# A change to a kernel

A Trainium2 kernel in raw Bass. Each change is traced through the code before it is run; then its result is given, and at the end why.

## The inputs

From the reference program:

~~~python
D_MODEL = 1024
BATCH = 1
SEQ = 512
DEPTH = 1
CHUNK = 64
Q_BLOCK = 128
SB_HEADS = 8
SB_HEAD_DIM = 64
DA_HEADS = 4
DA_HEAD_DIM = 64
SB_WIDTH = SB_HEADS * SB_HEAD_DIM
DA_WIDTH = DA_HEADS * 2 * DA_HEAD_DIM
IN_WIDTH = 3 * SB_WIDTH + 3 * DA_WIDTH
N_BRANCH = 2
ROPE_THETA = 500000.0
ROPE_DIM = DA_HEAD_DIM // 4
D_FF = ((8 * D_MODEL // 3 + 255) // 256) * 256
EPS = 1e-6
NEG_INF = -1e30
DEPTH_2 = 2
N_A_LAYERS = DEPTH_2 // 2
N_B_LAYERS = DEPTH_2 - N_A_LAYERS
CONV_WIDTH = 31
FOX_HEADS = 16
FOX_HEAD_DIM = D_MODEL // FOX_HEADS
MEM_LEN = 256
MEM_HEADS = 4
MEM_HEAD_DIM = D_MODEL // MEM_HEADS
D_FF_2 = 4 * D_MODEL
RMS_EPS = 1e-6
LN_EPS = 1e-5
_drawn_inputs = setup_inputs
def setup_inputs(seed=0):
    out = dict(first_inputs(seed))
    for name, value in second_inputs(seed + 1).items():
        if name != "x":
            out[name + "_2"] = value
    return out
def setup_inputs(seed=0):
    import zlib
    import numpy as np
    out = dict(_drawn_inputs(seed))
    spreads = {}
    factors = {'g_mix': 2.729,
     'g_q': 4.988,
     'g_k': 6.311,
     'lam_q1': 8.0,
     'lam_k2': 3.271,
     'g_sub': 5.567,
     'b_gate': 8.0,
     'g_ffn': 4.05,
     'norm_mix_g_2': 4.217,
     'norm_mem_g_2': 8.0,
     'norm_memsrc_g_2': 8.0,
     'conv_pw1_b_2': 8.0,
     'conv_dw_b_2': 5.806,
     'conv_ln_g_2': 3.746,
     'conv_ln_b_2': 8.0,
     'conv_pw2_b_2': 3.119,
     'kv_norm_g_2': 7.291,
     'norm_ff_g_2': 3.988}
    for name, (base, spread) in spreads.items():
        noise = np.random.default_rng([zlib.crc32(name.encode()), seed]).standard_normal(out[name].shape)
        drawn = base * np.exp(spread * noise) if base else spread * noise
        out[name] = __import__('jax').numpy.asarray(drawn.astype(out[name].dtype))
    for name, factor in factors.items():
        out[name] = (out[name] * factor).astype(out[name].dtype)
    return out
~~~

## The kernel

This version passes the check below. Parts that the changes do not touch are left out, as marked.

~~~python
from contextlib import ExitStack
import numpy as np
import concourse.bass as bass
from concourse import mybir
P = 128
T = 512
D = 1024
KD = D // P
QB = T // P
MEM = 256
MB = MEM // P
FF1 = 2816
# ... lines 13 to 15 left out
PAIRS = SBW // P
FOX_PAIRS = D // P
FOX_HEADS = 16
MEM_HEADS = 4
TAPS = 31
PE_TAPS = 5
# ... lines 22 to 28 stand in the diff
LAMBDA_INIT = 0.2
F32 = mybir.dt.float32
F32R = mybir.dt.float32r
BF16 = mybir.dt.bfloat16
U16 = mybir.dt.uint16
# ... lines 34 to 40 left out
COL = {}
# ... lines 42 to 47 left out
VEC_COLS = 4 * P
def bfloat16_bits(a):
    return (np.ascontiguousarray(a, np.float32).view(np.uint32) >> 16).astype(np.uint16)
def shape_constants():
# ... lines 52 to 59 left out
    before = (row < col).astype(np.float32)
    half_mean = (row // 64 == col // 64).astype(np.float32) / 64
    turn = np.zeros((P, P), np.float32)
    for base in (0, 64):
# ... lines 64 to 70 left out
    for base in (0, 64):
# ... lines 72 to 84 left out
class Units:
# ... lines 86 to 89 left out
    def take(self):
        self.n += 1
        return self.n - 1
    def count(self, n, each=1):
        if self.turn is None:
            return n * each
        return self.turn * (self.per * each) + n * each
    def loop(self, eng, turns, per):
        assert per % 2 == 0
        return _Loop(self, eng, turns, per)
class _Loop:
    def __init__(self, units, eng, turns, per):
        self.units, self.eng, self.turns, self.per = units, eng, turns, per
# ... lines 103 to 113 left out
TOTAL = 8 * PAIRS + 8 + 8 + 8 + 2 * FF1_TILES + 3 * 8 + 2 * KD + 8 + 2 * (16 + 8 * 2 * FF2_GROUPS) \
# ... lines 115 to 124 left out
def pick(x, i):
    if isinstance(i, int):
        return x[:, i]
    v = x[:, bass.ds(i, 1)]
    if len(v.shape) == 2:
        return v
    names = "abc"[:len(v.shape) - 2]
    return v.rearrange(f"p o {' '.join(names)} -> p (o {names[0]}) {' '.join(names[1:])}")
def span(x, start, size):
    return x[:, start:start + size] if isinstance(start, int) else x[:, bass.ds(start, size)]
def build(nc, A, out, stop=None):
    with ExitStack() as ctx:
# ... lines 137 to 140 left out
        HH = at("h_hi", 16, [P, KD, T], F32R)
        HL = at("h_lo", 32, [P, KD, T], F32R)
        RAW = at("raw", 48, [P, 2, KD, P])
        WH = at("w_hi", 56, [P, 2, KD, P], F32R)
        WL = at("w_lo", 64, [P, 2, KD, P], F32R)
        XN = at("x_rows", 80, [P, QB, D])
# ... lines 147 to 151 left out
        FH = at("f_hi", 80, [P, 8, T], F32R)
        FL = at("f_lo", 96, [P, 8, T], F32R)
        SG = at("f_gate", 112, [P, 2, T])
        F = at("f_full", 116, [P, 2, T])
# ... lines 156 to 205 left out
        RS = at("rs", 180, [P, T])
# ... lines 207 to 228 left out
        ST = at("stats", 199, [P, 64])
# ... lines 230 to 239 left out
        VEC = at("vec", 202.75, [P, VEC_COLS])
        SMALL = at("small", 204.75, [P, 64])
# ... lines 242 to 245 left out
        LAM, GSUB, FGB, EPSC, EPSL = (SMALL[:, i:i + 1] for i in range(5))
        BANKS = [ctx.enter_context(nc.psum_tensor(f"bank{i}", [P, 512], F32)) for i in range(8)]
        GB = BANKS[0:2]
        SBK = BANKS[2:6]
# ... lines 250 to 252 left out
        def sb_block(e, t):
            g, c = SB_IN[t]
            return sb_bank(e, g)[:, c:c + (t + 1) * P]
        def sb_part(x, g):
# ... lines 257 to 262 stand in the diff
            def __getattr__(self, name):
                if name not in self.made:
                    self.made[name] = ctx.enter_context(nc.semaphore(name))
                return self.made[name]
        s = Sems()
        raw_in = [s.raw_in0, s.raw_in1]
        bank_free = [s.bank_free0, s.bank_free1]
# ... lines 270 to 277 left out
        def _(sp):
            U = Units()
            def load(*halves):
                n = U.take()
                if n >= 2:
                    sp.wait_ge(s.w_lo, U.count(n - 1))
                for k0, src in halves:
                    k, c = src.shape[1], src.shape[2]
                    sp.dma_start(RAW[:, n % 2, k0:k0 + k, 0:c], src).then_inc(raw_in[n % 2], 16)
            def unit(w, col, k0=0, nk=KD, width=P):
                h = nk - 4
                c = slice(col, col + width) if isinstance(col, int) else bass.ds(col, width)
                load((0, w[:, k0:k0 + 4, c]), (4, w[:, k0 + 4:k0 + 4 + h, c]))
            def x_rows(half, done):
                for b in range(QB):
                    c = slice(half * T, (half + 1) * T)
                    sp.dma_start(XN[:, b, c], A["x"][0, b * P:(b + 1) * P, c]).then_inc(done, 16)
# ... lines 295 to 309 stand in the diff
            with U.loop(sp, PAIRS, 4) as i:
                heads(i, 3 * SBW, PAIRS)
            with U.loop(sp, 4, 2) as i:
                for j in range(2):
                    unit(w_gate, i * (2 * P) + (8 + j) * P)
# ... lines 315 to 323 left out
            def mem_load(slot, name, layer, m):
                c = slice(m * P, (m + 1) * P) if isinstance(m, int) else bass.ds(m * P, P)
                for k0 in (0, 4):
                    sp.dma_start(MW[slot][:, k0:k0 + 4, :], W[name][layer][:, k0:k0 + 4, c]).then_inc(mw_in[slot], 16)
# ... lines 328 to 385 left out
            for b in range(QB):
                sp.wait_ge(s.y_left, b + 1)
                sp.wait_ge(s.y_right, b + 1)
                sp.dma_start(out[0, b * P:(b + 1) * P, :], YR[:, b, :]).then_inc(s.y_out, 16)
            sp.wait_ge(s.y_out, 16 * QB)
        @block.gpsimd
        def _(pool):
            finals = [KD]
            def squares(x, ready, acc, width=T, done=None, tiles=KD):
# ... lines 395 to 403 left out
                last.then_inc(s.sumsq if done is None else done, 1)
            def last_squares():
                squares(X, lambda k: pool.wait_ge(s.x_final, finals[0] + k + 1), ACC, tiles=KD - 1)
            def x_squares():
                squares(X, lambda k: pool.wait_ge(s.x_final, finals[0] + k + 1), ACC)
# ... lines 409 to 415 stand in the diff
                .then_inc(s.first_in, 16)
            for i, t in enumerate((LATER, BEFORE, HALF_MEAN, TURN)):
                pool.dma_start(t[:], A["first"][:, i * P:(i + 1) * P]).then_inc(s.first_in, 16)
            pool.dma_start(COS[:], A["first"][:, 4 * P:4 * P + T]).then_inc(s.first_in, 16)
            pool.dma_start(SIN[:], A["first"][:, 4 * P + T:4 * P + 2 * T]).then_inc(s.first_in, 16)
            pool.dma_start(NAR[:].bitcast(U16), A["narrow"][:, 0:3 * P].rearrange("p (a b) -> p a b", b=P))\
                .then_inc(s.first_in, 16)
            pool.dma_start(UNSEEN[:].bitcast(U16), A["narrow"][:, 3 * P:4 * P]).then_inc(s.first_in, 16)
            pool.wait_ge(s.first_in, 16 * 13)
            def sb_masks(p):
                for i, (e, t) in enumerate((e, t) for e in range(2) for t in (0, 2, 1, 3)):
# ... lines 427 to 429 left out
                    pool.tensor_tensor(d, d, BEFORE[:], ALU.mult).then_inc(s.sb_spm, 1)
            def da_squares(n):
                for t, x in enumerate((QN, KN)):
                    pool.wait_ge(s.da_staged, n * 3 + (t + 1))
                    pool.tensor_tensor(SQD[:, t, :], x[:], x[:], ALU.mult).then_inc(s.da_sq, 1)
                for t, x in enumerate((QN, KN)):
                    pool.wait_ge(s.da_qn, n * 2 + (t + 1))
                    pool.tensor_tensor(RSD[t][:], x[:], COS[:], ALU.mult).then_inc(s.da_cos, 1)
# ... lines 438 to 442 left out
            pool.dma_start(MROWS[:], A["mem_2"][0].rearrange("(b p) d -> p b d", p=P)).then_inc(s.mem_in, 16)
            squares(MX, lambda k: pool.wait_ge(s.mem_cols, k // 2 + 1), ACCM, MEM, s.mem_sumsq)
            pool.wait_ge(s.mem_rs, 1)
            for k in range(KD):
                pool.tensor_tensor(MX[:, k, :], MX[:, k, :], RSM[:], ALU.mult).then_inc(s.mem_normed, 1)
            x_squares()
            for layer in range(2):
# ... lines 450 to 452 left out
                if layer == 0:
                    pool.dma_start(SEL[:].bitcast(U16), A["heads"].rearrange("p (h m) -> p h m", m=P)).then_inc(s.sel_in, 16)
                    pool.memset(CP[:], 0.0).then_inc(s.cp_zero, 1)
        @block.scalar
        def _(act):
            U = Units()
            norms, tiles = [1], [0]
            def split(v):
                act.wait_ge(raw_in[v % 2], U.count(2 * (v // 2 + 1), 16))
# ... lines 462 to 472 stand in the diff
                    evac(GB[n % 2], bank_free[n % 2])
            def norm(eps=EPSC, dst=None, src=TR):
                if dst is None:
                    act.wait_ge(s.ms, norms[0] + 1)
# ... lines 477 to 484 left out
                act.activation(dst[:], dst[:], ACT.Exp, scale=-0.5).then_inc(done, 1)
            finals = [0]
            def gained(m, gains):
                act.wait_ge(s.x_final, finals[0] + m + 1)
                for g, hi, _ in gains:
                    act.activation(pick(hi, m), pick(X, m), ACT.Identity, scale=span(VEC[:], m + g, 1))\
                        .then_inc(s.xg_hi, 1)
            def last_sums(gains, pieces=None):
                with U.loop(act, 4, 2) as i:
                    for j in range(2):
                        m = i * 2 + j
                        step(lambda bank, free: gained(m, gains), pieces(m) if pieces else ())
                finals[0] += KD
            def first_high(k):
# ... lines 499 to 508 stand in the diff
                act.wait_ge(s.xg_lo, k + 1)
                act.activation(X[:, k, :], X_BANKS[k][:], ACT.Copy).then_inc(s.x_final, 1)
            for k in range(4, 6):
                first_high(k)
            split(1)
            for k in range(6, KD):
# ... lines 515 to 531 stand in the diff
                    act.activation(dst[:].rearrange("p a b -> p (a b)"), src[:], ACT.Copy).then_inc(sem_out, 1)
                return f
            def sb_high(p):
                def oh():
                    act.wait_ge(s.sb_av, p * 2 + 2)
                    act.activation(pick(OAH, p), OB[:], ACT.Copy).then_inc(s.sb_oh, 1)
                return [] if p is None else [oh]
            def sb_constants():
                act.wait_ge(s.first_in, 16 * 13)
                act.activation(MINUS_FROM[:], LATER[:], ACT.Copy).then_inc(s.sb_hi, 1)
                act.activation(MINUS_ONES[:], ONES, ACT.Copy, scale=-1.0).then_inc(s.sb_hi, 1)
            def sb_split(p):
                def f():
                    act.wait_ge(s.sb_staged, p * 3 + 2)
                    if p >= 2:
                        act.wait_ge(s.sb_c, (p - 1) * 8)
                    act.activation(QH[p % 2][:], QN[:], ACT.Copy).then_inc(s.sb_hi, 1)
                    act.activation(KH[p % 2][:], KN[:], ACT.Copy).then_inc(s.sb_hi, 1)
                return f
# ... lines 551 to 564 left out
                    def f():
                        for g in range(3):
                            act.wait_ge(s.sb_spm, p * 8 + (4 * e + g + 2))
                            act.activation(sb_part(SPH[e], g), SP[e][g][:], ACT.Copy).then_inc(s.sb_sh, 1)
# ... lines 569 to 575 left out
            def da_pieces(n, prev):
# ... lines 577 to 583 left out
                def ex(b):
                    def f():
                        w = (b + 1) * P
                        act.wait_ge(s.da_nm, n * 4 + (b + 1))
                        for c, dst in enumerate((P1, P2)):
                            act.activation(dst[:, b % 2, 0:w], SBK[(2 * b + c) % 4][:, 0:w], ACT.Exp, scale=0.125,
                                           bias=ST[:, 8 * b + c:8 * b + c + 1],
                                           accum_out=ST[:, 8 * b + 2 + c:8 * b + 3 + c]).then_inc(s.da_exp, 1)
# ... lines 592 to 598 left out
                def f():
                    w = (b + 1) * P
                    act.wait_ge(s.da_tr, n * 4 + (b + 1))
                    act.activation(PT[:, b % 2, 0:w], TR[:, 0:w], ACT.Copy).then_inc(s.da_pt, 1)
                return f
            def squares(n):
                act.wait_ge(s.da_av, n * 4 + QB)
                for b in range(QB):
                    act.activation(ON[:, b, :], OB[:, b * P:(b + 1) * P], ACT.Square,
                                   accum_out=ST[:, 32 + b:33 + b])
            def root_log():
                act.activation(ST[:, 36:40], ST[:, 32:36], ACT.Ln, scale=1.0 / P, bias=EPSC)
            def root_exp():
                act.activation(ST[:, 40:44], ST[:, 36:40], ACT.Exp, scale=-0.5).then_inc(s.da_ro, 1)
            def da_late(n):
# ... lines 614 to 620 left out
                def oh():
                    act.wait_ge(s.da_g, n + 1)
                    act.activation(pick(OBH, n), DT2[:], ACT.Copy).then_inc(s.da_oh, 1)
                return [] if n is None else [da_pt(n, QB - 1), power, root, oh]
# ... lines 625 to 631 stand in the diff
            group([None] * 4, first[:1] + [sb_high(PAIRS - 1) + first[1]] + first[2:])
            with U.loop(act, PAIRS - 2, 4) as i:
                group([None] * 4, da_pieces(i + 1, i))
            group([None] * 4, da_pieces(PAIRS - 1, PAIRS - 2))
            group([None] * 4, [da_late(PAIRS - 1)[0:2], da_late(PAIRS - 1)[2:], [], []])
            act.wait_ge(s.gates_in, 1)
            with U.loop(act, 4, 2) as i:
                for j in range(2):
# ... lines 640 to 645 left out
                    def merged(bank, free):
                        act.wait_ge(s.mg_f, m + 1)
                        act.activation(pick(MGH, m), pick(GATES, m), ACT.Copy).then_inc(s.mg_hi, 1)
                    step(merged, [act.drain, sigmoids])
# ... lines 650 to 656 left out
            for tiles1 in (8, 8, 6):
                with U.loop(act, tiles1 // 2, 4) as i:
                    for j in range(2):
# ... lines 660 to 662 left out
                        def hidden(bank, free):
                            act.wait_ge(s.ff_full, i * 2 + (done + j + 1))
                            act.activation(pick(FH, i * 2 + j), F[:, j, :], ACT.Copy).then_inc(s.ff_hi, 1)
# ... lines 666 to 677 left out
            def memory_high(m):
                def f():
                    for layer in range(2):
                        act.activation(pick(MN[layer], m), pick(MX, m), ACT.Identity,
                                       scale=span(VEC[:], m + COL["norm_memsrc_g_2"] + KD * layer, 1)).then_inc(s.mn, 1)
# ... lines 683 to 772 left out
            relus = [0]
            def mlp(gains):
                for g in range(FF2_GROUPS):
                    with U.loop(act, 4, 2) as i:
                        for j in range(2):
                            n = relus[0]
                            def hidden(bank, free):
                                act.wait_ge(s.rl_full, i * 2 + (n + j + 1))
                                act.activation(pick(FH, i * 2 + j), F[:, j, :], ACT.Copy).then_inc(s.rl_hi, 1)
# ... lines 782 to 797 left out
            for layer in range(2):
# ... lines 799 to 823 left out
                    def f():
                        act.wait_ge(s.fx_staged, p * 3 + 2)
                        if not isinstance(p, int) or p > 0:
                            act.wait_ge(s.fx_s, p * 8)
                        act.activation(FQH[:], FQN[:], ACT.Copy).then_inc(s.fx_hi, 1)
                        act.activation(FKH[:], FKN[:], ACT.Copy).then_inc(s.fx_hi, 1)
                    return f
                def fox_pieces(p, prev, more=True):
                    def ex(x):
                        def f():
                            w = (x // 2 + 1) * P
                            act.wait_ge(s.fx_nm, p * 8 + (x + 1))
                            act.activation(FP[:, x % 2, 0:w], SBK[x % 4][:, 0:w], ACT.Exp, bias=ST[:, x:x + 1],
                                           accum_out=ST[:, 8 + x:9 + x]).then_inc(s.fx_exp, 1)
                        return f
                    def pt(x):
                        def f():
                            w = (x // 2 + 1) * P
                            act.wait_ge(s.fx_tr, p * 8 + (x + 1))
                            act.activation(FPT[:, x % 2, 0:w], TR[:, 0:w], ACT.Copy).then_inc(s.fx_pt, 1)
# ... lines 844 to 857 left out
            act.activation(ST[:, 40:44], TR[:, 0:QB], ACT.Sqrt, bias=EPSC).then_inc(s.y_rs, 1)
            act.wait_ge(s.y_turned, KD)
            act.wait_ge(s.y_rs, 2)
            for b in range(QB):
                act.activation(YR[:, b, T:D], SBK[b][:], ACT.Copy, scale=ST[:, 44 + b:45 + b]).then_inc(s.y_right, 1)
            assert U.n == TOTAL, (U.n, TOTAL)
        @block.vector
        def _(dve):
            U = Units()
            norms, tiles = [0], [0]
            def split(v):
# ... lines 869 to 884 stand in the diff
                norms[0] += 1
            def scaled(dst, scale=None, done=None, ready=None):
                def f(bank, free):
                    if ready is not None:
                        ready()
                    if scale is None:
                        dve.tensor_tensor(dst, bank[:], RS[:], ALU.mult).then_inc(free, 1)
                    else:
                        dve.scalar_tensor_tensor(out=dst, in0=bank[:], scalar=scale, in1=RS[:], op0=ALU.mult,
                                                 op1=ALU.mult).then_inc(free, 1)
# ... lines 895 to 898 left out
            def gained(m, gains, base):
                n = len(gains)
                for i, (g, hi, lo) in enumerate(gains):
                    dve.wait_ge(s.xg_hi, m * n + (base + i + 1))
                    dve.scalar_tensor_tensor(out=pick(lo, m), in0=pick(X, m), scalar=span(VEC[:], m + g, 1),
                                             in1=pick(hi, m).bitcast(F32), op0=ALU.mult, op1=ALU.subtract)\
                        .then_inc(s.xg_lo, 1)
            def group(evacs, pieces, between=((),) * 4):
                for j, e in enumerate(evacs):
                    step(e, pieces[j] if pieces else (), between[j])
            def first_low(k):
                g = COL["g_mix"] + k
                dve.wait_ge(s.xg_hi, k + 1)
                dve.scalar_tensor_tensor(out=HL[:, k, :], in0=X_BANKS[k][:], scalar=VEC[:, g:g + 1],
                                         in1=HH[:, k, :].bitcast(F32), op0=ALU.mult, op1=ALU.subtract)\
                    .then_inc(s.xg_lo, 1)
            def kept(k):
                dve.tensor_copy(X[:, k, :], X_BANKS[k][:]).then_inc(s.x_final, 1)
# ... lines 917 to 923 stand in the diff
            for k in range(6, KD):
                first_low(k)
# ... lines 926 to 931 stand in the diff
            last.then_inc(s.rs_diag, 1)
# ... lines 933 to 938 stand in the diff
            norms[0] += 1
            def sb_late(p):
                def ol():
                    dve.wait_ge(s.sb_oh, p + 1)
                    dve.tensor_tensor(pick(OAL, p), OB[:], pick(OAH, p).bitcast(F32), ALU.subtract)\
                        .then_inc(s.sb_out, 1)
                return [] if p is None else [ol]
            def sb_rest(p):
                def f():
                    for i, (full, hi, lo) in enumerate(((QN, QH, QL), (KN, KH, KL))):
                        dve.wait_ge(s.sb_hi, p * 2 + (i + 3))
                        dve.tensor_tensor(lo[p % 2][:], full[:], hi[p % 2][:].bitcast(F32), ALU.subtract)\
                            .then_inc(s.sb_cur, 1)
                return f
            def sb_pieces(p, prev, more=True):
                def softplus(e):
                    def f():
                        dve.wait_ge(s.sb_l, p * 2 + (e + 1))
                        for g in range(3):
                            dve.scalar_tensor_tensor(out=SP[e][g][:], in0=sb_bank(e, g), scalar=0.0,
                                                     in1=sb_part(T1[e], g), op0=ALU.max, op1=ALU.add)\
                                .then_inc(s.sb_sp, 1)
                    return f
                def low(e):
                    def f():
                        for g in range(3):
                            dve.wait_ge(s.sb_sh, p * 6 + (3 * e + g + 1))
                            dve.tensor_tensor(SPL[e][g][:], SP[e][g][:], sb_part(SPH[e], g).bitcast(F32),
                                              ALU.subtract).then_inc(s.sb_sl, 1)
# ... lines 968 to 987 left out
            def da_pieces(n, prev):
                def gained(t):
                    def f():
                        x = (QN, KN)[t]
                        g = COL[("g_q", "g_k")[t]]
                        dve.wait_ge(s.da_rs, n * 2 + (t + 1))
                        dve.scalar_tensor_tensor(out=x[:], in0=x[:], scalar=VEC[:, g:g + 1], in1=RSD[t][:],
                                                 op0=ALU.mult, op1=ALU.mult).then_inc(s.da_qn, 1)
                    return f
                def rope(t):
                    def f():
                        dve.wait_ge(s.da_rot, n * 2 + (t + 1))
                        dve.tensor_tensor(DT2[:], SBK[2 + t][:], SIN[:], ALU.mult)
                        dve.drain()
                        dve.wait_ge(s.da_cos, n * 2 + (t + 1))
                        dve.tensor_tensor((Q, K)[t][:], RSD[t][:], DT2[:], ALU.add).then_inc(s.da_cur, 1)
                        dve.drain()
# ... lines 1005 to 1033 left out
            def then(pieces, late):
                p, between = pieces
# ... lines 1036 to 1038 left out
            def staged(qn, kn, vn, sem, turned, scale=None):
                def ready():
                    if turned is not None:
                        dve.wait_ge(*turned)
                return [scaled(qn[:], scale, sem), scaled(kn[:], None, sem), scaled(vn[:], None, sem, ready)]
            def sb_evacs(g, turned):
                return staged(QN, KN, VN, s.sb_staged, turned, 0.125) + [gate(g)]
# ... lines 1046 to 1055 left out
            def lambda_one():
                dve.wait_ge(s.lam_exp, 1)
                dve.tensor_tensor(SMALL[0:1, 14:15], SMALL[0:1, 12:13], SMALL[0:1, 13:14], ALU.subtract)
                dve.drain()
                dve.tensor_scalar(SMALL[0:1, 15:16], SMALL[0:1, 14:15], LAMBDA_INIT, None, ALU.add)\
                    .then_inc(s.lam_one, 1)
# ... lines 1062 to 1068 stand in the diff
            group(da_evacs(1, (s.da_vt, 1)), *then(da_pieces(0, None), sb_late(PAIRS - 1)))
            with U.loop(dve, PAIRS - 2, 4) as i:
                group(da_evacs(i + 2, (s.da_vt, i + 2)), *da_pieces(i + 1, i))
            group([gate(8 + j) for j in range(4)], *da_pieces(PAIRS - 1, PAIRS - 2))
            group([gate(12 + j) for j in range(4)], [[], da_late(PAIRS - 1), [], []])
            dve.drain().then_inc(s.gates_in, 1)
            with U.loop(dve, 4, 2) as i:
                for j in range(2):
                    m = i * 2 + j
                    b2 = SBK[j]
                    def merged(bank, free):
# ... lines 1080 to 1082 left out
                        dve.tensor_tensor(c, c, b2[:], ALU.mult).then_inc(free, 1)
# ... lines 1084 to 1090 left out
            def residual(m, final, bias=None, gains=(), base=0):
                def f(bank, free):
                    x = pick(X, m)
                    if bias is None:
                        dve.tensor_tensor(x, bank[:], x, ALU.add).then_inc(free, 1)
                    else:
                        dve.scalar_tensor_tensor(out=x, in0=bank[:], scalar=span(VEC[:], m + bias, 1), in1=x,
# ... lines 1098 to 1104 stand in the diff
                highs[0] += KD * len(gains)
                if U.n + 8 == TOTAL:
                    for m in range(KD):
                        step(residual(m, final, bias, gains, base))
                        dve.tensor_scalar(YG[:, m, :], X[:, m, :],
                                          VEC[:, COL["final_norm_g_2"] + m:COL["final_norm_g_2"] + m + 1], None,
                                          ALU.mult).then_inc(s.y_gained, 1)
                    return
                with U.loop(dve, 4, 2) as i:
# ... lines 1114 to 1119 stand in the diff
            for tiles1 in (8, 8, 6):
                with U.loop(dve, tiles1 // 2, 4) as i:
                    for j in range(2):
                        def hidden(bank, free):
                            f = F[:, j, :]
                            dve.wait_ge(s.ff_gate, i * 2 + (done + j + 1))
                            dve.tensor_tensor(f, SG[:, j, :], bank[:], ALU.mult).then_inc(free, 1)
                            dve.drain()
                            dve.tensor_tensor(f, f, RS[:], ALU.mult).then_inc(s.ff_full, 1)
                            dve.drain()
                            dve.wait_ge(s.ff_hi, i * 2 + (done + j + 1))
                            dve.tensor_tensor(pick(FL, i * 2 + j), f, pick(FH, i * 2 + j).bitcast(F32),
                                              ALU.subtract).then_inc(s.ff_lo, 1)
# ... lines 1133 to 1177 left out
                    def f():
                        if prev is None:
                            return
                        if j == 0:
                            weights_of(prev)
                        taps(cut[j], cut[j + 1])
# ... lines 1184 to 1221 left out
            def memory_pieces(layer, n):
# ... lines 1223 to 1239 left out
                def ol():
                    for t, bank in enumerate((TR, SBK[3])):
                        dve.wait_ge(s.me_oh, 8 * layer + 2 * n + t + 1)
                        dve.tensor_tensor(OL[:, 2 * n + t, :], bank[:], OH[:, 2 * n + t, :].bitcast(F32),
                                          ALU.subtract).then_inc(s.me_out, 1)
                return [lambda: mx(0), lambda: mx(1), lambda: mx(2), lambda: mx(3), on, ol]
            def memory_attention(layer):
# ... lines 1247 to 1251 left out
                for n in range(3):
                    a = memory_pieces(layer, n)
                    step(q(2 * n + 2), late + a[0:3])
                    step(q(2 * n + 3), a[3:5])
                    late = a[5:]
                for f in late + memory_pieces(layer, 3):
                    f()
# ... lines 1259 to 1285 stand in the diff
                mlp([(COL["kv_norm_g_2"], HKH, HKL), (COL["norm_mix_g_2"] + KD, HH, HL)])
                normed()
                def forget(bank, free):
                    dve.tensor_tensor(LF[0:FOX_HEADS, 2, :], bank[0:FOX_HEADS, :], RS[0:FOX_HEADS, :], ALU.mult)\
                        .then_inc(free, 1)
# ... lines 1291 to 1296 left out
                def forget_rows():
                    dve.wait_ge(s.fg_turned, 1)
                    dve.tensor_scalar(LFT[:], TR[:, 0:QB * FOX_HEADS].rearrange("p (a b) -> p a b", b=FOX_HEADS), -1.0,
                                      None, ALU.mult).then_inc(s.fg_rows, 1)
# ... lines 1301 to 1315 left out
                    def f():
                        for i, (full, hi, lo) in enumerate(((FQN, FQH, FQL), (FKN, FKH, FKL))):
                            dve.wait_ge(s.fx_hi, p * 2 + (i + 1))
                            dve.tensor_tensor(lo[:], full[:], hi[:].bitcast(F32), ALU.subtract).then_inc(s.fx_cur, 1)
# ... lines 1320 to 1328 left out
                        def f():
                            w = (x // 2 + 1) * P
                            dve.wait_ge(s.fx_s, p * 8 + (x + 1))
                            dve.reduce_max(ST[:, 16 + x:17 + x], SBK[x % 4][:, 0:w], AX.X)
                            dve.drain()
                            dve.tensor_scalar(ST[:, x:x + 1], ST[:, 16 + x:17 + x], -1.0, None, ALU.mult)\
                                .then_inc(s.fx_nm, 1)
# ... lines 1336 to 1363 left out
            dve.reciprocal(ST[:, 44:48], ST[:, 40:44]).then_inc(s.y_rs, 1)
# ... lines 1365 to 1369 left out
            assert U.n == TOTAL, (U.n, TOTAL)
        @block.tensor
        def _(pe):
            U = Units()
# ... lines 1374 to 1384 stand in the diff
                for i, (k, other, hi, lo, start, stop) in enumerate(terms):
                    if ready is not None:
                        ready(i)
                    o = (bank if other is None else other[r])[:, 0:n]
                    pe.matmul(o, WH[:, r, k, :], hi, start=start, stop=False)
                    pe.matmul(o, WH[:, r, k, :], lo, start=False, stop=False)
                    last = pe.matmul(o, WL[:, r, k, :], hi, start=False, stop=stop)
                    if i == len(terms) - 1:
# ... lines 1393 to 1401 stand in the diff
                for j, u in enumerate(units):
                    mine = {k - 4 * j: v for k, v in hooks.items() if 4 * j - 0.5 <= k < 4 * j + 3.5}
                    u(mine)
            def mean_of(acc, done):
# ... lines 1406 to 1411 left out
            def first_unit(hi, lo, gains=1):
                base = lows[0]
                lows[0] += KD * gains
                full(hi, lo, lambda k: pe.wait_ge(s.xg_lo, base + k * gains + 1), {NORM_HOOK: [norm]})
# ... lines 1416 to 1422 stand in the diff
                return f
            def x_columns(k):
                for b in range(QB):
                    last = turn(X_BANKS[k][:, b * P:(b + 1) * P], XN[:, b, k * P:(k + 1) * P])
                last.then_inc(s.x_cols, 1)
            def rs_to_all():
# ... lines 1429 to 1438 left out
            def plain(ready=None):
                return lambda hooks: full(HH, HL, ready, hooks)
            def turned(src, sem_in, need, sem_out, dst=TR):
                def f():
                    pe.wait_ge(sem_in, need)
                    for b in range(QB):
                        last = turn(dst[:, b * P:(b + 1) * P], src[:, b * P:(b + 1) * P])
                    last.then_inc(sem_out, 1)
                return f
            def turned_o(src, sem_in, need, sem_out, dst=TR):
                def f():
                    pe.wait_ge(sem_in, need)
                    for b in range(QB):
                        last = turn(dst[:, b * P:(b + 1) * P], src[:, b, :])
                    last.then_inc(sem_out, 1)
# ... lines 1454 to 1470 left out
            def merged_hooks(*parts):
                hooks = {}
# ... lines 1473 to 1490 left out
                    def f():
                        pe.wait_ge(s.sb_cur, p * 2 + 2)
                        if p > 0:
                            pe.wait_ge(s.sb_x, (p - 1) * 6 + (2 if i == 0 else 6))
                        if i == 3:
                            pe.wait_ge(s.sb_z, p * 8 + 4)
                        scores(Z_ORDER[i], True)
# ... lines 1498 to 1543 left out
            def da_hooks(n, prev):
# ... lines 1545 to 1551 left out
                    def f():
                        pe.wait_ge(s.da_sq, n * 2 + (t + 1))
                        if t == 0 and isinstance(n, int) and n == 0:
                            pe.wait_ge(s.sb_x, PAIRS * 6)
                        pe.matmul(SBK[t][:], HALF_MEAN[:], SQD[:, t, :], start=True, stop=True).then_inc(s.da_ms, 1)
                    return f
                def rot(t):
                    def f():
                        pe.wait_ge(s.da_qn, n * 2 + (t + 1))
                        pe.matmul(SBK[2 + t][:], TURN[:], (QN, KN)[t][:], start=True, stop=True)\
                            .then_inc(s.da_rot, 1)
# ... lines 1563 to 1575 left out
                                .then_inc(s.da_s, 1)
                    return f
                mine = {0.5: [bd(0), bd(1)], 3.5: [rot(0)], 4: [rot(1)], 6: [sc(0)], 6.5: [sc(1)], 8.5: [sc(2)],
                        9.5: [vt], 10.5: [sc(3)], 11.5: [da_tr(n, 0)], 12.5: [da_av(n, 0), da_tr(n, 1)],
# ... lines 1580 to 1588 stand in the diff
                group([plain()] * 4, sb_hooks(p, p - 1 if p > 0 else None))
            group([plain()] * 4, merged_hooks(da_hooks(0, None), sb_late(PAIRS - 1)))
            with U.loop(pe, PAIRS - 2, 4) as i:
                group([plain()] * 4, da_hooks(i + 1, i))
# ... lines 1593 to 1603 left out
                def f():
                    pe.wait_ge(s.y_gained, k + 1)
                    if k == 4:
                        pe.wait_ge(s.y_copied, QB)
                    for b in range(QB):
                        last = turn(SBK[b][:, k % 4 * P:(k % 4 + 1) * P], YG[:, k, b * P:(b + 1) * P])
                    last.then_inc(s.y_turned, 1)
# ... lines 1611 to 1623 left out
            def square_behind(hi, lo, sem, base, hooks, early):
# ... lines 1625 to 1631 left out
                hooks = dict(hooks)
# ... lines 1633 to 1810 left out
            def memory_attention(layer):
                first_unit(HH, HL)
                hooks = {}
# ... lines 1814 to 1819 left out
                hooks = {h * 0.5: fs for h, fs in memory_hooks(layer, 3, 0).items()}
                square_behind(OH, OL, s.me_out, 8 * layer, hooks, 6)
            relus = [0]
            def mlp():
                for g in range(FF2_GROUPS):
                    turns = 4
# ... lines 1826 to 1832 stand in the diff
                    square(FH, FL, s.rl_lo, relus[0])
                    relus[0] += 8
            for layer in range(2):
                memory_attention(layer)
# ... lines 1837 to 1853 left out
                def fox_hooks(p, prev):
# ... lines 1855 to 1899 left out
                    hooks = {}
# ... lines 1901 to 1920 left out
                hooks = {h * 0.55: fs for h, fs in fox_hooks(FOX_PAIRS - 1, FOX_PAIRS - 2).items()}
# ... lines 1922 to 1947 left out
~~~

## The check

Each version is built for the chip and then run in the instruction-level simulator with its race detector on. The run must end, and the outputs must be finite and agree with the reference within bounds. A version can fail by a data race, a semaphore race, a deadlock, NaN or inf, wrong values, a read of memory that it has not written, or a refusal by the build. The simulator fills memory that was never written with NaN and refuses most reads of bytes that still belong to an earlier tile.

## Change 1, to the kernel above

~~~diff
--- before.py
+++ after.py
@@ -22,7 +22,7 @@
 PAD = TAPS - 1
 FOX_STEP, FOX_TR, FOX_AV = 1.0, 1.5, 3.0
 PE_TAPS_LAST = 14
-NORM_HOOK = 2.5
+NORM_HOOK = 2
 EPS = 1e-6
 LN_EPS = 1e-5
 NEG = -1e30
@@ -257,6 +257,7 @@
             c, w = SB_PARTS[g]
             return x[:, c:c + w]
         X_BANKS = SBK + [OB, TR] + SBK[0:2]
+        FIRST_BANKS = [GB[0], GB[1], SBK[2], SBK[3]]
         class Sems:
             def __init__(self):
                 self.made = {}
@@ -295,15 +296,19 @@
             always = A["always"].rearrange("p (a b) -> p a b", b=P)
             sp.dma_start(CON[:, 0:1, :], always[:, 0:1, :]).then_inc(s.con_in, 16)
             x_rows(0, s.x_in)
-            sp.dma_start(VEC[:], A["vectors"]).then_inc(s.vec_in, 16)
+            sp.dma_start(VEC[:, 0:P], A["vectors"][:, 0:P]).then_inc(s.vec_in, 16)
             w_in, w_gate = W["w_in"][0], W["w_gate"][0]
             def heads(p, first, gate, started=0):
                 for j in range(started, 3):
                     unit(w_in, p * P + (first + j * SBW))
                 unit(w_gate, p * P + gate * P)
-            unit(w_in, 0)
+            U.take()
+            sp.dma_start(RAW[:, 0, 0:4, :], w_in[:, 0:4, 0:P]).then_inc(s.raw_first, 16)
+            for k in (4, 6):
+                sp.dma_start(RAW[:, 0, k:k + 2, :], w_in[:, k:k + 2, 0:P]).then_inc(raw_in[0], 16)
             x_rows(1, s.x_right_in)
             sp.dma_start(CON[:, 1:4, :], always[:, 1:4, :]).then_inc(s.x_right_in, 16)
+            sp.dma_start(VEC[:, P:VEC_COLS], A["vectors"][:, P:VEC_COLS]).then_inc(s.x_right_in, 16)
             heads(0, 0, 0, 1)
             with U.loop(sp, PAIRS - 1, 4) as i:
                 heads(i + 1, 0, 0)
@@ -409,7 +414,7 @@
                 finals[0] += KD
             for col, value in ((EPSC, EPS), (EPSL, LN_EPS)):
                 pool.memset(col, value).then_inc(s.eps, 1)
-            pool.wait_ge(s.x_right_in, 16 * (QB + 1))
+            pool.wait_ge(s.x_right_in, 16 * (QB + 2))
             for i, name in enumerate(("lam_q1", "lam_k1", "lam_q2", "lam_k2")):
                 pool.dma_start(LAMS[0:1, i, :], A[name]).then_inc(s.first_in, 16)
             pool.dma_start(SMALL[0:FOX_HEADS, 2:3], A["fgate_b_2"].rearrange("(h o) -> h o", o=1))\
@@ -462,11 +467,11 @@
                 if v >= 2:
                     act.wait_ge(s.unit_done, U.count(v - 1))
                 act.activation(WH[:, v % 2], RAW[:, v % 2], ACT.Copy).then_inc(s.w_hi, 1)
-            def step(evac, before=()):
+            def step(evac, before=(), split_done=False):
                 for piece in before:
                     piece()
                 n = U.take()
-                if n + 2 < TOTAL:
+                if n + 2 < TOTAL and not split_done:
                     split(n + 2)
                 act.wait_ge(s.unit_done, U.count(n + 1))
                 if evac is not None:
@@ -499,10 +504,15 @@
                 act.wait_ge(s.x_cols, k + 1)
                 act.activation(HH[:, k, :], X_BANKS[k][:], ACT.Identity,
                                scale=VEC[:, COL["g_mix"] + k:COL["g_mix"] + k + 1]).then_inc(s.xg_hi, 1)
+            act.wait_ge(s.eps, 2)
+            act.activation(ST[:, 36:37], EPSC, ACT.Identity, scale=EPSL)
             act.wait_ge(s.vec_in, 16)
             for k in range(2):
                 first_high(k)
-            split(0)
+            act.wait_ge(s.raw_first, 16)
+            act.activation(WH[:, 0, 0:4], RAW[:, 0, 0:4], ACT.Copy).then_inc(s.half_hi, 1)
+            act.wait_ge(raw_in[0], 32)
+            act.activation(WH[:, 0, 4:KD], RAW[:, 0, 4:KD], ACT.Copy).then_inc(s.w_hi, 1)
             for k in range(2, 4):
                 first_high(k)
             for k in range(2):
@@ -515,17 +525,19 @@
                 first_high(k)
             finals[0] += KD
             act.wait_ge(s.x_in, 16 * QB)
-            act.wait_ge(s.x_right_in, 16 * (QB + 1))
+            act.wait_ge(s.x_right_in, 16 * (QB + 2))
             for b in range(QB):
-                last = act.activation(XN[:, b, :], XN[:, b, :], ACT.Square, accum_out=ST[:, b:b + 1])
-            act.wait_ge(s.eps, 2)
+                act.activation(XN[:, b, :], XN[:, b, :], ACT.Square, accum_out=ST[:, b:b + 1])
+                if b == 1:
+                    split(2)
             act.drain()
             act.activation(ST[:, 8:12], ST[:, 0:4], ACT.Ln, scale=1.0 / D, bias=EPSC)
             act.drain()
             act.activation(ST[:, 12:16], ST[:, 8:12], ACT.Exp, scale=-0.5).then_inc(s.sumsq, 1)
-            def group(evacs, pieces):
+            split(3)
+            def group(evacs, pieces, splits_done=0):
                 for j, e in enumerate(evacs):
-                    step(e, pieces[j] if pieces else ())
+                    step(e, pieces[j] if pieces else (), j < splits_done)
             def turned_v(dst, sem_in, sem_out, n, src=TR):
                 def f():
                     act.wait_ge(sem_in, n + 1)
@@ -625,7 +637,7 @@
             def lambda_exp():
                 act.wait_ge(s.lam_dots, 1)
                 act.activation(SMALL[0:1, 12:14], SMALL[0:1, 10:12], ACT.Exp).then_inc(s.lam_exp, 1)
-            group([None] * 4, [[], [], [lambda_exp, sb_constants], [sb_split(0)]])
+            group([None] * 4, [[], [], [lambda_exp, sb_constants], [sb_split(0)]], splits_done=2)
             for p in range(PAIRS):
                 group([None] * 4, sb_pieces(p, p - 1 if p > 0 else None, p + 1 < PAIRS))
             first = da_pieces(0, None)
@@ -869,16 +881,16 @@
                 dve.wait_ge(s.w_hi, U.count(v + 1))
                 dve.tensor_tensor(WL[:, v % 2], RAW[:, v % 2], WH[:, v % 2].bitcast(F32), ALU.subtract)\
                     .then_inc(s.w_lo, 1)
-            def step(evac, before=(), between=()):
+            def step(evac, before=(), between=(), bank=None, split_done=False):
                 for piece in before:
                     piece()
                 n = U.take()
                 if evac is not None:
                     dve.wait_ge(s.unit_done, U.count(n + 1))
-                    evac(GB[n % 2], bank_free[n % 2])
+                    evac(GB[n % 2] if bank is None else bank, bank_free[n % 2])
                 for piece in between:
                     piece()
-                if n + 2 < TOTAL:
+                if n + 2 < TOTAL and not split_done:
                     split(n + 2)
             def normed():
                 dve.wait_ge(s.rs, norms[0] + 1)
@@ -917,7 +929,12 @@
             dve.wait_ge(s.vec_in, 16)
             for k in range(2):
                 first_low(k)
-            split(0)
+            dve.wait_ge(s.half_hi, 1)
+            dve.tensor_tensor(WL[:, 0, 0:4], RAW[:, 0, 0:4], WH[:, 0, 0:4].bitcast(F32), ALU.subtract)\
+                .then_inc(s.half_lo, 1)
+            dve.wait_ge(s.w_hi, 1)
+            dve.tensor_tensor(WL[:, 0, 4:KD], RAW[:, 0, 4:KD], WH[:, 0, 4:KD].bitcast(F32), ALU.subtract)\
+                .then_inc(s.w_lo, 1)
             for k in range(2, 6):
                 first_low(k)
             split(1)
@@ -926,6 +943,7 @@
             for k in (5, 2, 3, 4):
                 kept(k)
             highs[0] += KD
+            split(2)
             dve.wait_ge(s.sumsq, 1)
             for b in range(QB):
                 last = dve.tensor_scalar(DIAG_RS[:, b, :], IDENT, ST[:, 12 + b:13 + b], None, ALU.mult)
@@ -933,6 +951,7 @@
             for k in (6, 7):
                 kept(k)
             dve.tensor_scalar(GSUB, VEC[:, COL["g_sub"]:COL["g_sub"] + 1], 1.0 - LAMBDA_INIT, None, ALU.mult)
+            split(3)
             dve.wait_ge(s.ms, 1)
             dve.tensor_copy(RS[:], TR[:]).then_inc(s.rs, 1)
             dve.drain()
@@ -1062,7 +1081,9 @@
             def lambda_all():
                 dve.wait_ge(s.lam_all, 1)
                 dve.tensor_copy(LAM, OB[:, 0:1]).then_inc(s.lam_copied, 1)
-            group(sb_evacs(0, None), [[], [lambda_dots], [lambda_one], [lambda_all, sb_rest(0)]])
+            for j, (evac, pieces) in enumerate(zip(sb_evacs(0, None),
+                                                   ([], [lambda_dots], [lambda_one], [lambda_all, sb_rest(0)]))):
+                step(evac, pieces, bank=FIRST_BANKS[j], split_done=j < 2)
             for p in range(PAIRS - 1):
                 group(sb_evacs(p + 1, (s.sb_vt, p + 1)), *sb_pieces(p, p - 1 if p > 0 else None))
             group(da_evacs(0, (s.sb_vt, PAIRS)), *sb_pieces(PAIRS - 1, PAIRS - 2, False))
@@ -1098,7 +1119,6 @@
                                                  op0=ALU.add, op1=ALU.add).then_inc(free, 1)
                     if final:
                         dve.drain().then_inc(s.x_final, 1)
-                        gained(m, gains, base)
                 return f
             def to_stream(final=True, bias=None, gains=(), pieces=None):
                 base = highs[0]
@@ -1114,6 +1134,7 @@
                     for j in range(2):
                         m = i * 2 + j
                         step(residual(m, final, bias, gains, base), pieces(m) if pieces else ())
+                        gained(m, gains, base)
             to_stream(gains=[(COL["g_ffn"], HH, HL)])
             normed()
             done = 0
@@ -1259,27 +1280,37 @@
             relus = [0]
             def mlp(gains):
                 for g in range(FF2_GROUPS):
-                    with U.loop(dve, 4, 2) as i:
+                    def hidden(j, tile):
+                        n = relus[0]
+                        def f(bank, free):
+                            x, f = SG[:, j, :], F[:, j, :]
+                            dve.tensor_tensor(x, bank[:], RS[:], ALU.mult).then_inc(free, 1)
+                            dve.drain()
+                            dve.scalar_tensor_tensor(out=f, in0=x, scalar=0.0, in1=x, op0=ALU.max, op1=ALU.mult)\
+                                .then_inc(s.rl_full, 1)
+                            dve.drain()
+                            dve.wait_ge(s.rl_hi, tile + (n + 1))
+                            dve.tensor_tensor(pick(FL, tile), f, pick(FH, tile).bitcast(F32), ALU.subtract)\
+                                .then_inc(s.rl_lo, 1)
+                        return f
+                    turns = 4
+                    if g == 0:
+                        split(U.n + 2)
+                        normed()
+                        step(hidden(0, 0), split_done=True)
+                        step(hidden(1, 1))
+                        step(hidden(0, 2), bank=SBK[0])
+                        step(hidden(1, 3))
+                        turns = 2
+                    with U.loop(dve, turns, 2) as i:
                         for j in range(2):
-                            n = relus[0]
-                            def hidden(bank, free):
-                                x, f = SG[:, j, :], F[:, j, :]
-                                dve.tensor_tensor(x, bank[:], RS[:], ALU.mult).then_inc(free, 1)
-                                dve.drain()
-                                dve.scalar_tensor_tensor(out=f, in0=x, scalar=0.0, in1=x, op0=ALU.max, op1=ALU.mult)\
-                                    .then_inc(s.rl_full, 1)
-                                dve.drain()
-                                dve.wait_ge(s.rl_hi, i * 2 + (n + j + 1))
-                                dve.tensor_tensor(pick(FL, i * 2 + j), f, pick(FH, i * 2 + j).bitcast(F32),
-                                                  ALU.subtract).then_inc(s.rl_lo, 1)
-                            step(hidden)
+                            step(hidden(j, i * 2 + (8 - 2 * turns + j)))
                     relus[0] += 8
                     last = g == FF2_GROUPS - 1
                     to_stream(final=last, gains=gains if last else ())
             for layer in range(2):
                 memory_attention(layer)
                 to_stream(gains=[(COL["norm_ff_g_2"] + KD * layer, HH, HL)])
-                normed()
                 if layer == 1:
                     mlp(())
                     break
@@ -1374,11 +1405,14 @@
             norms = [1]
             def turn(dst, src, ident=None):
                 return pe.transpose(dst, src, IDENT if ident is None else ident)
-            def unit(terms, ready=None, hooks=None, n=T):
+            def unit(terms, ready=None, hooks=None, n=T, spare=None):
                 u = U.take()
                 r, bank = u % 2, GB[u % 2]
-                pe.wait_ge(s.w_lo, U.count(u + 1))
-                if u >= 2:
+                if u > 0:
+                    pe.wait_ge(s.w_lo, U.count(u + 1))
+                if spare is not None:
+                    bank = spare
+                elif u >= 2:
                     v = u // 2
                     pe.wait_ge(bank_free[r], v if U.turn is None else U.turn * (U.per // 2) + v)
                 hooks = hooks or {}
@@ -1393,9 +1427,9 @@
                         last.then_inc(s.unit_done, 1)
                     for f in hooks.get((i - 1) / 2, ()):
                         f()
-            def full(hi, lo, ready=None, hooks=None, n=T, nk=KD):
+            def full(hi, lo, ready=None, hooks=None, n=T, nk=KD, spare=None):
                 unit([(k, None, hi[:, k, :], lo[:, k, :], k == 0, k == nk - 1) for k in range(nk)],
-                     ready, hooks, n)
+                     ready, hooks, n, spare)
             def after(sem, base):
                 return lambda k: pe.wait_ge(sem, base + k + 1)
             def group(units, hooks):
@@ -1416,7 +1450,7 @@
             pe.wait_ge(s.con_in, 16)
             def x_turned(k):
                 def f():
-                    pe.wait_ge(s.x_right_in, 16 * (QB + 1))
+                    pe.wait_ge(s.x_right_in, 16 * (QB + 2))
                     if k >= 6:
                         pe.wait_ge(s.x_final, k - 5)
                     x_columns(k)
@@ -1580,9 +1614,17 @@
                         13.5: [da_av(n, 1)], 14: [da_tr(n, 2)]}
                 return merged_hooks(mine, da_late(prev)) if prev is not None else mine
             lows[0] += KD
-            full(HH, HL, lambda k: pe.wait_ge(s.xg_lo, k + 1),
-                 {0: [x_turned(4), x_turned(5)], 1: [x_turned(6), x_turned(7)]})
-            group([plain()] * 3, {3: [rs_to_all], 9: [lambda_to_all]})
+            def first_ready(k):
+                if k == 0:
+                    pe.wait_ge(s.half_lo, 1)
+                if k == 4:
+                    pe.wait_ge(s.w_lo, 1)
+                pe.wait_ge(s.xg_lo, k + 1)
+            full(HH, HL, first_ready, {0: [x_turned(4), x_turned(5)], 1: [x_turned(6), x_turned(7)]})
+            full(HH, HL)
+            pe.wait_ge(s.x_final, 6)
+            full(HH, HL, hooks={0.5: [rs_to_all]}, spare=FIRST_BANKS[2])
+            full(HH, HL, hooks={1: [lambda_to_all]}, spare=FIRST_BANKS[3])
             pe.wait_ge(s.lam_copied, 1)
             pe.wait_ge(s.first_in, 16 * 13)
             for p in range(PAIRS):
@@ -1826,7 +1868,9 @@
                     if g == 0:
                         first_unit(HH, HL)
                         full(HH, HL)
-                        turns = 3
+                        full(HH, HL, spare=SBK[0])
+                        full(HH, HL)
+                        turns = 2
                     with U.loop(pe, turns, 2):
                         full(HH, HL)
                         full(HH, HL)
~~~

### Trace

1. Inventory, in diff order.
- `NORM_HOOK` goes from 2.5 to 2: `norm` runs after term i=5 of a unit instead of i=6.
- `FIRST_BANKS` = GB[0], GB[1], SBK[2], SBK[3].
- SP: VEC load split (columns 0:P on vec_in, the rest on x_right_in); the unit 0 load split over `raw_first` and raw_in[0].
- Pool, ACT and PE: x_right_in waits become 16*(QB+2).
- ACT: `split_done`; an early activation into ST[:,36]; weight 0 copied in halves (`half_hi`, `w_hi`); split(2) and split(3) moved early.
- DVE: matching halves (`half_lo`, `w_lo`), early split(2) and split(3), `bank=` in `step`, first group through FIRST_BANKS.
- DVE: `gained` moved from `residual` to after `step`; `mlp` peeled, one tile from SBK[0], `normed` moved inside.
- PE: `spare` bank without a bank_free wait; w_lo wait dropped for u=0; first four units rewritten; mlp unit 2 into SBK[0].

2. DMA counts. x_right_in gets 4 row loads, CON and VEC: 6*16 = 96 = 16*(QB+2). All three printed waits want 96, the full total. raw_in[0] for unit 0 gets two DMAs = 32, so split(2) still wants 64, which load(2) completes. `raw_first` gets 16 from one DMA. The counts close.

3. VEC. The early readers, `first_high` and `first_low`, use only g_mix after vec_in. That its columns lie in 0:128 depends on the left-out COL lines. GSUB reads g_sub after DVE's sumsq wait; ACT passed x_right_in ≥ 96 before producing sumsq. This closes for g_sub.

4. The early activation reads EPSC and EPSL after `act.wait_ge(s.eps, 2)`, so both memsets have landed. ST[:,36] is rewritten by root_log before its real use. Harmless.

5. Weight 0. ACT writes WH k 0..3, half_hi=1, then k 4..7, w_hi=1. DVE waits half_hi 1, then w_hi 1, giving half_lo=1 and w_lo=1. PE's `first_ready` waits half_lo at k=0 and w_lo at k=4. SP's load(2) waits w_lo ≥ 1, posted by DVE's later half, behind the first on its FIFO queue. Every byte is covered.

6. Does split(2) before sumsq deadlock? ACT split(2) needs raw_in[0]=64 and unit_done ≥ 1. Unit 0 needs xg_lo up to 8 and the x_turned hooks; ACT has issued all eight first_high, and DVE issues all first_low before its split(2). x_turned(6) and (7) need x_final 1 and 2, from ACT's two copies. Then w_hi=3, w_lo=3. ACT posts sumsq before split(3), which needs unit_done ≥ 2; unit 1 has no hooks. DVE posts rs_diag before its split(3). Unit 2's `rs_to_all` follows rs_diag. No cycle.

7. Are SBK[2] and SBK[3] free for units 2 and 3? x_columns(2) and (3) data sit there, read by first_high, first_low and kept. PE waits x_final ≥ 6: two from ACT and four from `kept` (5,2,3,4). DVE's kept calls come after first_low(5), hence after xg_hi ≥ 6, hence after ACT's two copies were issued. Entry is guarded.

8. Lambda chain. Unit 3's hook at i=3 needs lambda_one, run before DVE's unit 2 wait; it needs lam_exp, before ACT's unit 2 wait. w_lo ≥ 4 came from DVE's early split(3). It progresses.

9. How are units 2 and 3 released to the next writers of those banks? In the DVE loop, step 2 evacuates SBK[2] into VN and posts bank_free0=2. Step 3 is `[lambda_all, sb_rest(0)]` first, then `unit_done ≥ 4`, then gate(0) reading SBK[3] and posting bank_free1=2. The order on DVE is lam_copied=1, sb_cur=1, sb_cur=2, and only then the read of SBK[3].

10. PE after unit 3: `pe.wait_ge(s.lam_copied, 1)`, first_in, then group p=0. Neither covers the SBK[3] read. Unit 4 (r=0) waits w_lo ≥ 5, posted by split(4) in DVE step 2, and bank_free0 ≥ 2, which covers the VN read of SBK[2]. Only unit 5 (r=1) waits bank_free1 ≥ 2, the gate(0) read. So hooks inside unit 4 run with SBK[3] possibly still being read.

11. Which hooks are in unit 4? The score hook for p=0 waits only `sb_cur ≥ 2`; the sb_x wait is under `p > 0`. At i==3 it adds sb_z ≥ 4, about the scores themselves. sb_cur=2 is posted just before the gate evacuation, so this wait releases PE exactly as DVE starts on SBK[3]. Before the change the evacuation read GB[1], guarded for every writer by bank_free1.

12. Do these scores write SBK[3] before unit 5? The sb_bank and hook-position lines are left out. Evidence in print: a pair's z blocks fill three bank groups for each of two heads, and the first DA hook at 0.5 already waits for `s.sb_x ≥ PAIRS*6` before writing SBK[0], so the previous pair's banks are vacated at the very start of a group. Scores then fit at the earliest positions, with masks, softplus and products behind them. The head-group parts likely cannot avoid SBK[3] with GB in use by the projections. A score write there in unit 4 is unordered with gate(0). The Trainium skill's PSUM page says a TensorE write and a VectorE read on one bank and quadrant collide. This one stays open.

13. `gained` after step. In to_stream, residual's drain posts x_final, then split(n+2), which needs ACT's split(n+2), which needs only unit n. Then gained waits xg_hi. With final False the one printed call passes empty gains, so the loop is empty. No cycle.

14. mlp. DVE's split(U.n+2) before normed writes WL of unit n's slot. It waits w_hi for n+2, and ACT posts that only after unit_done for n, so WL is no longer read. Unit n's norm hook needs the mean inputs, not DVE's normed. Tiles are 0,1,2,3 and then i*2+4+j for two turns: 4..7. PE has 4 units plus 2*2. rl_hi counts match tile+n+1. `normed` is called once per mlp, matching the removed call.

15. SBK[0] in mlp: unit n+2 follows first_unit, whose xg_lo waits lie behind memory attention's evacuations. Unit n+4 waits for the evacuation of n+2 through bank_free, ahead of later SBK[0] users. Unlike step 10, nothing from a hook gets in between.

16. Weighing. Counts, splits and the mlp peel close. The open place is the exit from FIRST_BANKS[3]: gate(0)'s read of SBK[3] is signalled only by bank_free1, first awaited at unit 5, while scores in unit 4 are released by the earlier sb_cur=2. The unseen bank map and hook positions are the only thing that could save it. The forecast is a data race on that PSUM bank.

Verdict before the run: it fails with a data race (chance of passing: 35 in 100).

### Result

The version failed with a data race.

~~~text
PsumBankConflict: PSUM bank conflict (core 0): DVE READ(bank5) and the earlier PE WRITE(bank5) both use PSUM bank 5, partitions 0-31, and nothing orders them: the earlier instruction is PE instruction #148 and engine DVE is only synchronized with PE instructions through #133.
Prior Instruction I-8378 :  PE Matmult out=[dt.float32@bank5_set:[[512, 128], [1, 128]]] in=[dt.float32r@m_a_q_hi0_154_set+33152:[[512, 64], [1, 128]], dt.float32r@m_a_k_lo0_160_set+33152:[[512, 64], [1, 128]]] start_tensor_calc=False stop_tensor_calc=True tile_size=(64, 128) tile_position=(64, 0)  update:S[sb_z]++1
Current Instruction I-4990 : DVE TensorTensor wait:S[unit_done]>=4 out=[dt.float32@m_gates_56_set:[[8192, 128], [1, 512]]] in=[dt.float32@bank5_set:[[512, 128], [1, 512]], dt.float32@m_rs_132_set:[[512, 128], [1, 512]]] op=AluOpType.mult  update:S[bank_free1]++1
~~~

## Trying a fix

Step 12 found this fault: bank5 is SBK[3], PE #148 is a score matmul posting sb_z, and I-4990 is gate(0)'s read, waiting unit_done 4 and posting bank_free1. DVE is synchronized with PE only through #133. PE must await bank_free1 at 2 before the score hooks.

~~~diff
--- before.py
+++ after.py
@@ -1627,4 +1627,5 @@
             full(HH, HL, hooks={1: [lambda_to_all]}, spare=FIRST_BANKS[3])
             pe.wait_ge(s.lam_copied, 1)
+            pe.wait_ge(bank_free[1], 2)
             pe.wait_ge(s.first_in, 16 * 13)
             for p in range(PAIRS):
~~~

Units 1 and 3 give bank_free1 its first two increments, so the wait holds PE until gate(0) has read SBK[3]. That read needs unit 3, lambda_all and sb_rest(0), and nothing from unit 4, so no cycle forms. The third increment follows unit 5, behind the wait. SBK[2] is already covered by bank_free0 at unit 4. The remaining risk is a second fault later on, in the peeled mlp or the moved gained calls. Chance of passing: 85 in 100.

The patched version passed the check.

The run confirms that the race is gone and that the wait causes no deadlock; the patched version was not run on a chip. The patch cures the fault and keeps `spare=FIRST_BANKS[3]`. It gives up the overlap of gate(0)'s evacuation with the part of unit 4 ahead of its first write to SBK[3]; the same wait in the first score hook would likely hold back less. The printed lines show no second place to mend.

## Why change 1 failed

The rule comes from the Trainium skill's page on PSUM: a TensorE write and a VectorE read in one bank and quadrant collide, so the read has to be signalled before the write may start. A count that DVE posts ahead of the read does not signal it. Before the change unit 3 used GB[1], whose next projection writer waits for the evacuation through `bank_free1`, and the scores went to other banks. A chip could be harmed, by that collision or by gates computed from scores (not run).

The trace in hindsight. The forecast of the trace was right, and steps 9 to 11 decided it. Step 12 rested on left-out lines: the bank map and the hook positions were inferred from the `sb_x` wait in the DA hook. The failing run settles that doubt, since a score matmul does write SBK[3] with nothing to order it against gate(0)'s read. Step 3 left the columns of g_mix to unseen lines. The patched version passed with the same VEC split, which answers it for the simulator. The moved `gained` and the mlp peel of steps 13 to 15 are likewise unchanged in the patched version.

To carry over. When a result is moved into a PSUM bank that other work also writes, check that the next write to that bank is ordered after the evacuating read. A semaphore posted by an earlier piece on the same engine does not cover that read.
